# A change to a kernel

A Trainium2 kernel in raw Bass. Each change is traced through the code before it is run; then its result is given, and at the end why.

## The inputs

From the reference program:

~~~python
D_MODEL = 1024
BATCH = 1
SEQ = 256
DEPTH = 2
DEC_BATCH = 8
DEC_SEQ = 8
PAST_LEN = 2048
PAGE_SIZE = 128
N_META = 16
GDN_HEADS = 4
GDN_DK = 128
GDN_DV = 128
GDN_QK_W = GDN_HEADS * GDN_DK
GDN_V_W = GDN_HEADS * GDN_DV
GDN_CONV = 4
GDN_CONV_CH = 2 * GDN_QK_W + GDN_V_W
CHUNK = 64
SC_CH = D_MODEL - GDN_V_W
SC_CONV = 3
D_FF = 2816
NORM_EPS = 1e-6
L2_EPS = 1e-6
OFF_Q = 0
OFF_K = OFF_Q + GDN_QK_W
OFF_V = OFF_K + GDN_QK_W
OFF_Z = OFF_V + GDN_V_W
OFF_BETA = OFF_Z + GDN_V_W
OFF_A = OFF_BETA + GDN_HEADS
OFF_B = OFF_A + GDN_HEADS
OFF_C = OFF_B + SC_CH
OFF_H = OFF_C + SC_CH
PROJ_W = OFF_H + SC_CH
kernel_name = "hymba_gdn_shortconv_macaron_step"
_drawn_inputs = setup_inputs
def setup_inputs(seed: int = 0) -> dict:
    key = jax.random.key(seed)
    ks = jax.random.split(key, 20)
    nrm = jax.random.normal
    dt = jnp.exp(jax.random.uniform(ks[9], (DEPTH, GDN_HEADS), minval=math.log(1e-3), maxval=math.log(1e-1)))
    return {
        "x_prompt": nrm(ks[0], (BATCH, SEQ, D_MODEL), jnp.float32),
        "x_sample": nrm(ks[1], (DEC_BATCH, DEC_SEQ, D_MODEL), jnp.float32),
        "state_gdn": 0.1 * nrm(ks[2], (DEPTH, DEC_BATCH, GDN_HEADS, GDN_DK, GDN_DV), jnp.float32),
        "cache_gdn_conv": nrm(ks[3], (DEPTH, DEC_BATCH, GDN_CONV - 1, GDN_CONV_CH), jnp.float32),
        "cache_sconv": nrm(ks[4], (DEPTH, DEC_BATCH, SC_CONV - 1, SC_CH), jnp.float32),
        "meta_tokens": nrm(ks[5], (N_META, D_MODEL), jnp.float32),
        "w_in": nrm(ks[6], (DEPTH, D_MODEL, PROJ_W), jnp.float32) * D_MODEL ** -0.5,
        "w_out": nrm(ks[7], (DEPTH, D_MODEL, D_MODEL), jnp.float32) * D_MODEL ** -0.5,
        "conv_gdn": nrm(ks[8], (DEPTH, GDN_CONV, GDN_CONV_CH), jnp.float32) * GDN_CONV ** -0.5,
        "conv_sc": nrm(ks[10], (DEPTH, SC_CONV, SC_CH), jnp.float32) * SC_CONV ** -0.5,
        "a_log": jnp.log(jax.random.uniform(ks[11], (DEPTH, GDN_HEADS), minval=1.0, maxval=16.0)),
        "dt_bias": dt + jnp.log(-jnp.expm1(-dt)),
        "gdn_norm": 1.0 + 0.01 * nrm(ks[12], (DEPTH, GDN_DV), jnp.float32),
        "norm_gains": 1.0 + 0.01 * nrm(ks[13], (DEPTH, 6, D_MODEL), jnp.float32),
        "ffn1_gate": nrm(ks[14], (DEPTH, D_MODEL, D_FF), jnp.float32) * D_MODEL ** -0.5,
        "ffn1_up": nrm(ks[15], (DEPTH, D_MODEL, D_FF), jnp.float32) * D_MODEL ** -0.5,
        "ffn1_down": nrm(ks[16], (DEPTH, D_FF, D_MODEL), jnp.float32) * D_FF ** -0.5,
        "ffn2_gate": nrm(ks[17], (DEPTH, D_MODEL, D_FF), jnp.float32) * D_MODEL ** -0.5,
        "ffn2_up": nrm(ks[18], (DEPTH, D_MODEL, D_FF), jnp.float32) * D_MODEL ** -0.5,
        "ffn2_down": nrm(ks[19], (DEPTH, D_FF, D_MODEL), jnp.float32) * D_FF ** -0.5,
    }
def setup_inputs(seed=0):
    import zlib
    import numpy as np
    out = dict(_drawn_inputs(seed))
    spreads = {}
    factors = {}
    for name, (base, spread) in spreads.items():
        noise = np.random.default_rng([zlib.crc32(name.encode()), seed]).standard_normal(out[name].shape)
        drawn = base * np.exp(spread * noise) if base else spread * noise
        out[name] = jnp.asarray(drawn.astype(out[name].dtype))
    for name, factor in factors.items():
        out[name] = (out[name] * factor).astype(out[name].dtype)
    return out
~~~

## The kernel

This version passes the check below. Parts that the changes do not touch are left out, as marked.

~~~python
import itertools
from contextlib import ExitStack
import numpy as np
import concourse.bass as bass
from concourse import mybir
F32 = mybir.dt.float32
F32R = mybir.dt.float32r
ALU = mybir.AluOpType
ACT = mybir.ActivationFunctionType
AXIS = mybir.AxisListType
P = 128
DEPTH = 2
D_MODEL = 1024
KT = D_MODEL // P
HEADS = 4
N_PROMPT, N_META = 256, 16
SEQS, SEQ_T = 8, 8
N_SAMPLE = SEQS * SEQ_T
# ... lines 19 to 21 left out
C_TILE = 2
# ... lines 23 to 33 left out
G_LEN, S_LEN = G_SEQ0 + SEQS * G_STEP, S_SEQ0 + SEQS * S_STEP
N_UP, N_DOWN, N_IN, N_OUT = FT, 2 * KT, 14, 4
# ... lines 36 to 54 left out
SMALL_MASKS = ["pair", "ident", "lv2", "lv4", "lv8", "lv8_meta", "lv16"]
LEVELS = {0: [2, 4, 8, 16, 32, 64], 1: [2, 4, 8, 16, 32, 64], 2: [2, 4, 8]}
ORDER = [2, 0, 1]
PARTS = 3
PART_KT = [(0, 3), (3, 6), (6, KT)]
LAG = 2
PER_SLOT = 2
NO_PRODUCTS = ("unit", "nt", "o_inv", "o_low", "spread", "key_hi", "key_lo", "key_twin", "val_hi", "val_lo", "val_twin", "mirror", "place", "o_scale")
# ... lines 63 to 69 stand in the diff
for n in range(4):
    TILES += [("c", n), ("h", n)]
TILE_OF = {tile: i for i, tile in enumerate(TILES)}
HALVED = {c for c in range(CHUNKS) if not any(at <= c < at + N_DOWN for at in AT_DOWN)}
PIECE = list(itertools.accumulate([2 if c in HALVED else 1 for c in range(CHUNKS)], initial=0))
def end_of_chunk(c):
    if c < AT_IN:
        return c
# ... lines 78 to 82 left out
def delta_stages():
    after = {("kst",): [(("vt", C_TILE), LAG)]}
    for n, t in enumerate(ORDER):
# ... lines 86 to 89 left out
        for m in levels:
            after["x", t, m] = [(("nt", t), 1) if m == 2 else (("y", t, m // 2), LAG)]
            if m == SQUARE:
                after["place", t] = [(("mirror", t, m // 2), 1)]
            if m == 2 * SQUARE:
                after["x", t, m].append((("place", t), 1))
                after["yt", t, m] = [(("x", t, m), LAG)]
                continue
            after["y", t, m] = [(("x", t, m), LAG)]
# ... lines 99 to 106 left out
        read = ("ks", t) if n > 0 else ("kst",)
# ... lines 108 to 118 left out
    for half in range(2):
# ... lines 120 to 126 left out
    for k, (h, half) in enumerate(pairs):
# ... lines 128 to 137 left out
def mixer_steps():
    tiles, first = 2 * N_IN, 4
    end = (tiles - first) * PARTS
    steps = [("entry",), ("gate_rows",), ("evac", 0), ("evac", 1), ("gate_read",), ("tap", 0), ("tap", 1)]
    slot_work = [[] for _ in range(end)]
# ... lines 143 to 155 left out
    for i in range(2 * HEADS):
# ... lines 157 to 159 left out
        slot_work[rows_at[i]].append(("sq_sum", i))
        if i + 2 < 2 * HEADS and rows_at[i] >= (conv_at[i + 2] + 2 if i + 2 in conv_at else 0):
            slot_work[rows_at[i]].append(("sq", i + 2))
            sq_at[i + 2] = rows_at[i]
    for i, at in conv_at.items():
        slot_work[at] += [("tap", tile[i]), ("conv", tile[i])]
        slot_work[at + 1].append(("silu", tile[i]))
        if i < 2 * HEADS and sq_at[i] > rows_at[i - 2]:
            slot_work[sq_at[i]].append(("sq", i))
    scores_at = rows_at[2 * HEADS - 1] + 1
    slot_work[scores_at].append(("norms",))
    for n, t in enumerate(ORDER):
        slot_work[scores_at + 2 * n].append(("qk", t))
        slot_work[scores_at + 2 * n + 1].append(("kk", t))
    for i in range(QKV_T + 4, tiles - 1):
        if (i - QKV_T - 8) % 2:
            slot_work[(i + 1 - first) * PARTS] += [("tap", i), ("conv", i)]
    for n in range(4):
        at = (TILE_OF["z", n] + 1 - first) * PARTS
        slot_work[max(at, gates_at + 4)].append(("silu", TILE_OF["z", n]))
    silu_end = conv_at[QKV_T - 1] + 1
    slot_work[silu_end + 1].append(("key_norms",))
    for i in range(first, tiles - 1):
        if i % 2:
            at = (i + 1 - first) * PARTS
            slot_work[at].insert(0, ("hi", i // 2, 0))
# ... lines 186 to 193 stand in the diff
    after = delta_stages()
    followers = {name: [] for name in after}
    for name, before in after.items():
        for other, lag in before:
# ... lines 198 to 204 stand in the diff
        return max([path(other) + max(lag, 1) for other, lag in followers[name]], default=0)
    left = sorted(after, key=lambda name: -path(name))
    at = {}
    def fill(now):
        chosen, products = [], 0
        for name in list(left):
            if products + (name[0] not in NO_PRODUCTS) <= PER_SLOT and now >= earliest.get(name, 0) and \
                    all(other in at and at[other] + lag <= now for other, lag in after[name]):
                chosen.append([name])
# ... lines 214 to 218 left out
    for now in range(end):
        i, p = first + now // PARTS, now % PARTS
        steps.append(("part", i, p))
        if p == PARTS - 1:
            steps.append(("evac", i))
        fillers = fill(now)
        ahead = [work for work in fillers[:1] if work[0][0] not in BEHIND]
        steps += sum(ahead, []) + slot_work[now] + sum(fillers[len(ahead):], [])
    now, tail = end, [("finish",)]
    while left:
        assert now < end + 20
        steps += sum(fill(now), [])
        if tail:
            steps.append(tail.pop())
        now += 1
    steps += tail + [("out_o", 0), ("out_o", 1), ("out_o", 2), ("out", 0), ("out", 1), ("out_o", 3)]
    return steps + [("out", m) for m in range(2, KT)]
# ... lines 236 to 242 stand in the diff
    for step in mixer_steps():
        if step[0] in EVACUATED_BY and step != ("o", C_TILE):
            order.append(step)
            engine = EVACUATED_BY[step[0]]
            left_psum[step] = (engine, n[engine])
            n[engine] += 1
    return order, left_psum, n
class Signal:
    def __init__(self, sem, per_layer=0, by=1):
        self.sem, self.per, self.by = sem, per_layer, by
    def at(self, n, layer=0):
        return (layer * self.per + n + 1) * self.by
class Chain:
    def __init__(self, engine, sem):
        self.engine, self.sem, self.n = engine, sem, 0
    def step(self, ins):
        ins.then_inc(self.sem, 1)
        self.n += 1
        self.engine.wait_ge(self.sem, self.n)
def decoder_trunk(nc, io):
    ctx = ExitStack()
    with ctx:
# ... lines 265 to 273 left out
        def sb(name, shape, dt=F32):
            return place(name, shape, dt, region(size(shape)))
        def stack(at, *specs):
            out = []
            for name, shape, dt in specs:
                out.append(place(name, shape, dt, at))
                at += (size(shape) + 31) // 32 * 32
            return out, at
        X = sb("X", [P, KT, T])
        XH = sb("XH", [P, KT, TP], F32R)
        XL = sb("XL", [P, KT, TP], F32R)
# ... lines 285 to 287 left out
        WH = [sb(f"WH{i}", [P, A_LEN], F32R) for i in range(SLOTS)]
        W8R = sb("W8R", [P, KT * 8])
        W8X = sb("W8X", [P, KT, 4 * HEADS], F32R)
        SEQ_S = sb("SEQ_S", [P, SEQS, HEADS, P])
        PR_S = sb("PR_S", [P, HEADS, P])
        PAR_ALL = sb("PAR_ALL", [P, DEPTH, N_PAR])
        HALF_G = sb("HALF_G", [P, DEPTH, 2, KT])
        EPSC = sb("EPSC", [P, 2])
        HIST_G = sb("HIST_G", [P, DEPTH, QKV_T, SEQS, G_HIST])
        HIST_S = sb("HIST_S", [P, DEPTH, 4, SEQS, S_HIST])
# ... lines 298 to 303 stand in the diff
        sq_at = region(3 * TP * 4)
        (SQX0, SQX1, ACCY), sq_end = stack(sq_at, ("SQX0", [P, TP], F32), ("SQX1", [P, TP], F32), ("ACCY", [P, TP], F32))
        (XM0, XM1), xm_end = stack(sq_at, ("XM0", [P, HEADS, P], F32), ("XM1", [P, HEADS, P], F32))
        SQX = [SQX0, SQX1]
        assert xm_end <= sq_end - (TP - T) * 4
        SQY = [sb(f"SQY{i}", [P, TP]) for i in range(2)]
        ACCX = sb("ACCX", [P, TP])
        TMP = [sb(f"TMP{i}", [P, T]) for i in range(2)]
        RC = sb("RC", [P, 4, TT])
        NEW_G = sb("NEW_G", [P, QKV_T, 1 + SEQS, G_HIST])
        NEW_S = sb("NEW_S", [P, 4, 1 + SEQS, S_HIST])
        TOK = sb("TOK", [P, 16, TT, HEADS])
        B8 = sb("B8", [P, TT, 2 * HEADS])
        NEG_A = sb("NEG_A", [P, DEPTH, HEADS])
        SEQ_EL = sb("SEQ_EL", [P, HEADS, SEQS + 1])
        SEQ_GB = sb("SEQ_GB", [P, HEADS, SEQS + 1])
        SSQ = sb("SSQ", [P, TT, 2 * HEADS])
# ... lines 321 to 324 left out
        (EXT,), at = stack(e_end - size([P, 2 * HEADS, G_LEN]), ("EXT", [P, QKV_T, G_LEN], F32))
        (OH, _, OL), _ = stack(at, ("OH", [P, HEADS, TP], F32R), ("OV", [P, HEADS, TP], F32),
                                  ("OL", [P, HEADS, TP], F32R))
        (QKV, UEXT, ZS, BY, QKM), at = stack(
            at, ("QKV", [P, QKV_T, TP], F32), ("UEXT", [P, 4, S_LEN], F32), ("ZS", [P, HEADS, T], F32),
            ("BY", [P, 4, T], F32), ("QKM", [P, TT, HEADS, P], F32))
# ... lines 331 to 348 left out
        (VS, CV0, CV1, RB2), at = stack(g_at, ("VS", [P, TT, HEADS, P], F32), ("CV0", [P, G_LEN], F32),
                                   ("CV1", [P, G_LEN], F32), ("RB2", [P, T], F32))
# ... lines 351 to 356 left out
        (DA, EGB, KST), at = stack(y_at, ("DA", [P, TT, HEADS, P], F32), ("EGB", [P, HEADS, P], F32),
                                   ("KST", [P, HEADS, P], F32))
# ... lines 359 to 365 left out
        NVP = DA
        PS = ctx.enter_context(nc.psum_tensor("PS", [P, 8, 512], F32))
        GROUP_ORDER, LEFT_PSUM, N_EVAC = delta_groups()
        GROUP_INDEX = {name: n for n, name in enumerate(GROUP_ORDER)}
        def sig(name, per, by=1):
            return Signal(ctx.enter_context(nc.semaphore(name)), per, by)
        def sem(name):
            return ctx.enter_context(nc.semaphore(name))
# ... lines 374 to 377 left out
        y_done = sig("y_done", KT // 2)
        raw_in = [[sig(f"raw_in{i}_{half}", 0, 16) for half in range(2)] for i in range(SLOTS)]
        w8_in, states_in = sig("w8_in", 1, 16), sig("states_in", 1, 16)
        w8_hi, w8_lo = sig("w8_hi", 1), sig("w8_lo", 1)
        split_hi, split_lo = sig("split_hi", PIECE[-1]), sig("split_lo", PIECE[-1])
        products, first_cols = sig("products", PRODUCTS), sig("first_cols", 2)
        x_hi, x_lo, x_sq, x_new = (sig(n, 3 * KT) for n in ("x_hi", "x_lo", "x_sq", "x_new"))
        y_copied, y_sq, y_scaled = (sig(n, 3 * KT) for n in ("y_copied", "y_sq", "y_scaled"))
        x_acc, y_acc = sig("x_acc", 3), sig("y_acc", 3 * (KT - 1))
        x_cols, x_root, x_inv, x_rows, x_rb = (sig(n, 3) for n in ("x_cols", "x_root", "x_inv", "x_rows", "x_rb"))
        y_cols, y_root, y_inv, y_rows = (sig(n, 3) for n in ("y_cols", "y_root", "y_inv", "y_rows"))
        gate_scaled, up_scaled, silu_done, h_full, h_hi, h_lo = (
            sig(n, 2 * FT) for n in ("gate_scaled", "up_scaled", "silu_done", "h_full", "h_hi", "h_lo"))
        hist_set = sig("hist_set", 1)
        proj_read = sig("proj_read", 2 * N_IN)
        tap0, conv_done = sig("tap0", QKV_T + 4), sig("conv_done", QKV_T)
        act_out = sig("act_out", QKV_T + 4)
        qk_sq, sq_summed = sig("qk_sq", 2 * HEADS), sig("sq_summed", 2 * HEADS)
# ... lines 396 to 402 stand in the diff
        to_act, to_dve = sig("to_act", 3 + TT), sig("to_dve", 1 + TT)
        gate_g = sig("gate_g", 1)
        dd_raw, dd_exp = sig("dd_raw", TT), sig("dd_exp", TT)
        pair_set, turned = sig("pair_set", TT), sig("turned", TT)
        mirrored = sig("mirrored", sum(m < SQUARE for levels in LEVELS.values() for m in levels))
        inverse_blank, placed = sig("inverse_blank", 1), sig("placed", C_TILE)
        filled = sig("filled", len(GROUP_ORDER))
        evac = {"dve": sig("evac_dve", N_EVAC["dve"]), "act": sig("evac_act", N_EVAC["act"])}
        kst_zero = sig("kst_zero", 1)
        seq_spread = sig("seq_spread", 2 * HEADS)
        key_hi, key_lo, key_twin = sig("key_hi", 2), sig("key_lo", 2), sig("key_twin", 2)
        val_hi, val_lo, val_twin = sig("val_hi", 2), sig("val_lo", 2), sig("val_twin", 2)
        o_inv, o_full, o_scaled = sig("o_inv", TT), sig("o_full", 1), sig("o_scaled", C_TILE)
        states_out, hist_out = sig("states_out", 2, 16), sig("hist_out", 2, 16)
        out_sem = sem("out_sem")
        chain_dve, chain_act = sem("chain_dve"), sem("chain_act")
        def mask(name, width=P):
            return MK[:, MASKS.index(name), 0:width]
# ... lines 421 to 428 left out
        def bank(i):
            return PS[:, i, :]
        def heads_bank(name):
            return PS[:, 5 + GROUP_INDEX[name] % 3, :].rearrange("p (h n) -> p h n", h=HEADS)
# ... lines 433 to 445 left out
        P16 = PS[:, 4, 0:48].rearrange("p (t c) -> p t c", t=TT)
        CUM = PS[:, 5 + GROUP_INDEX["cum",] % 3, :]
# ... lines 448 to 450 left out
        QK_COLS = PS[:, 4, 48:72].rearrange("p (t c) -> p t c", t=TT)
        O_COLS = PS[:, 4, 72:72 + HEADS]
        Y_COLS, X_COLS = PS[:, 7, 400:400 + TT], PS[:, 6, 400:400 + TT]
        Y_ROWS, X_ROWS = PS[:, 7, 0:TP], PS[:, 6, 0:TP]
        (BETA, G, GC, EG, NEG_EG, KTS, EL, NK, CK, WQ, RO, T0, T1, T2, T3, T4) = (TOK[:, i, :, :] for i in range(16))
        def qT(cols):
            return QKV[:, 0:HEADS, cols]
        def kT(cols):
            return QKV[:, HEADS:2 * HEADS, cols]
        def vT(cols):
            return QKV[:, 2 * HEADS:3 * HEADS, cols]
        def tcols(t):
            return slice(t * P, (t + 1) * P)
# ... lines 464 to 467 left out
            return PAR_ALL[:, layer, at:at + 1]
        def proj_bank(i):
            return i if i < 4 else 7 if i == 4 else (i - 5) % 3
        def up_bank(c, half):
            return 2 * (c % 3) + half
        def down_bank(m):
            return 2 + m % 4
# ... lines 475 to 481 stand in the diff
        def quad(n):
            return slice(n * QUAD, (n + 1) * QUAD)
        KEY_HI, KEY_LO = [(0, 1), (0, 1)], [(2, 3), (2, 3)]
        VAL_HI, VAL_LO = [(0, 2), (1, 3)], [(1, 3), (0, 2)]
        SILUS = [TILES[step[1]] for step in STEPS if step[0] == "silu"]
        program = ctx.enter_context(nc.Block())
        def slot_of(layer, c):
# ... lines 489 to 495 left out
        def piece(c, half):
            return slice(half * A_LEN // 2, (half + 1) * A_LEN // 2) if c in HALVED else slice(0, chunk_length(c))
# ... lines 498 to 502 left out
        def tokens(f):
            return T if f < 2 * DEPTH - 1 else N_PROMPT + N_SAMPLE
        def mixed(layer):
            return T if layer < DEPTH - 1 else N_PROMPT + N_SAMPLE
        def tile_tokens(layer, i):
            return mixed(layer) if TILES[i][0] in ("z", "b") else T
        def silu_of(kind, n, layer):
            return act_out.at(SILUS.index((kind, n)), layer)
# ... lines 511 to 515 left out
        def _(sp):
# ... lines 517 to 524 left out
            def load_half(layer, c, half):
                slot, cols = slot_of(layer, c), piece(c, half)
                sp.dma_start(RAW[slot][:, cols], source(layer, c)[:, cols]).then_inc(raw_in[slot][half].sem, 16)
            def load(layer, c):
                if (layer, c) >= (0, SLOTS):
                    old = ahead(layer, c, -SLOTS) if c >= SLOTS else (layer - 1, c - SLOTS + CHUNKS)
                    if old[1] in LAST_BUT_ONE:
                        sp.wait_ge(first_cols.sem, first_cols.at(LAST_BUT_ONE.index(old[1]), old[0]))
# ... lines 533 to 552 left out
            for layer in range(DEPTH):
                for c in range(CHUNKS):
# ... lines 555 to 567 left out
                    if c == 8:
                        if layer > 0:
                            sp.wait_ge(states_out.sem, states_out.at(1, layer - 1))
                        sp.dma_start(SEQ_S[:, :, :, :], io["states"][layer]).then_inc(states_in.sem, 16)
                    if (layer, c) >= (0, SLOTS):
                        load(layer, c)
            for g in range(KT // 2):
                sp.wait_ge(y_done.sem, y_done.at(g))
                own = slice(2 * g, 2 * g + 2)
                sp.dma_start(io["y"][:, own, :], X[:, own, 0:N_PROMPT + N_SAMPLE]).then_inc(out_sem, 16)
            sp.wait_ge(out_sem, 16 * KT // 2)
        @program.gpsimd
        def _(pool):
# ... lines 581 to 586 left out
            for layer in range(DEPTH):
# ... lines 588 to 597 left out
                pool.memset(KST[:, :, :], 0.0).then_inc(kst_zero.sem, 1)
                if layer > 0:
                    pool.wait_ge(hist_out.sem, hist_out.at(1, layer - 1))
                for step in STEPS:
                    what, t = step[0], step[-1]
                    if what == "evac" and TILES[t][0] == "qkv":
                        n = TILES[t][1]
                        pool.wait_ge(proj_read.sem, proj_read.at(t, layer))
# ... lines 606 to 619 left out
                    elif what == "evac" and TILES[t][0] == "h":
                        n = TILES[t][1]
                        pool.wait_ge(proj_read.sem, proj_read.at(t, layer))
# ... lines 623 to 631 left out
                pool.dma_start(io["state_s"][layer], SEQ_S[:, :, :, :]).then_inc(states_out.sem, 16)
# ... lines 633 to 635 left out
        def _(act):
            ch = Chain(act, chain_act)
            def split_high(layer, c, half):
                if layer == DEPTH:
                    return
                slot, cols = slot_of(layer, c), piece(c, half)
                act.wait_ge(*landed(layer, c, half))
                act.activation(WH[slot][:, cols], RAW[slot][:, cols], ACT.Copy).then_inc(split_hi.sem, 1)
# ... lines 644 to 647 left out
            def x_high(layer, j, m):
# ... lines 649 to 655 left out
                act.activation(XH[:, m, 0:T], X[:, m, :], ACT.Copy, scale=gain(layer, j, 0, m)).then_inc(x_hi.sem, 1)
            def x_square(layer, j, m):
                act.activation(SQ8[:, m, :], X[:, m, :], ACT.Square).then_inc(x_sq.sem, 1)
# ... lines 659 to 678 left out
            def out_tile(layer, j, m, b, n, done, ps, acc_value):
# ... lines 680 to 682 left out
                act.activation(SQY[b][:, 0:n], ps[:, 0:n], ACT.Square).then_inc(y_sq.sem, 1)
                scale = gain(layer, j, 1, m) if (layer, j) == (DEPTH - 1, 2) else 1.0
                act.activation(hidden(Y, m, n), ps[:, 0:n], ACT.Copy, scale=scale).then_inc(y_copied.sem, 1)
# ... lines 686 to 693 left out
            def ffn(layer, s):
                j, n = 2 * s, tokens(2 * layer + s)
                act.preload_act_table(ACT.Silu)
                def up_tile(c, k):
# ... lines 698 to 700 left out
                    act.activation(hidden(HH, c, n), HF[k][:, 0:n], ACT.Copy).then_inc(h_hi.sem, 1)
# ... lines 702 to 716 left out
            def tap0_of(layer, i):
# ... lines 718 to 720 left out
                act.wait_ge(proj_read.sem, proj_read.at(i, layer))
# ... lines 722 to 734 left out
            def silu(layer, i):
                kind, n = TILES[i]
                if kind == "z":
                    act.wait_ge(proj_read.sem, proj_read.at(i, layer))
                    act.activation(ZS[:, n, 0:mixed(layer)], ZS[:, n, 0:mixed(layer)], ACT.Silu).then_inc(act_out.sem, 1)
                elif kind == "qkv":
# ... lines 741 to 744 left out
                    act.activation(seqs(QKV[:, n, N_PROMPT:N_PROMPT + N_SAMPLE]),
                                   seqs(cv[:, G_SEQ0:])[:, :, 0:SEQ_T], ACT.Silu).then_inc(act_out.sem, 1)
            def evacuated(ins):
                ins.then_inc(evac["act"].sem, 1)
            def group(name, layer):
                act.wait_ge(filled.sem, filled.at(GROUP_INDEX[name], layer))
                return heads_bank(name)
# ... lines 752 to 756 left out
            def mixer(layer):
                act.preload_act_table(ACT.Exp)
                for step in STEPS:
# ... lines 760 to 766 left out
                    elif what == "sq":
# ... lines 768 to 770 left out
                        act.activation(SQX[t % 2][:, :], QKV[:, t, :], ACT.Square).then_inc(qk_sq.sem, 1)
# ... lines 772 to 782 left out
                    elif what == "cum":
                        act.wait_ge(filled.sem, filled.at(GROUP_INDEX[step], layer))
# ... lines 785 to 799 left out
                    elif what == "kt":
                        act.wait_ge(evac["act"].sem, evac["act"].at(LEFT_PSUM["cum",][1], layer))
                        if t != C_TILE:
                            act.wait_ge(filled.sem, filled.at(GROUP_INDEX["x", t, LEVELS[t][-1]], layer))
                        scaled_copy(KTL[:, t, :, :], step, layer, KTS[:, t, :])
                    elif what == "place":
                        act.wait_ge(inverse_blank.sem, inverse_blank.at(0, layer))
                        act.wait_ge(mirrored.sem, mirrored.at(NTH["mirror", t, SQUARE // 2], layer))
                        for b in range(2):
                            act.activation(N64[t][block(b), :, block(b)], NB[t][block(b), :, :], ACT.Copy)
                        for b in (3, 2, 1, 0):
                            ins = act.activation(MI[block(b), t, :, block(b)], MB[t][block(b), :, :], ACT.Copy)
                        ins.then_inc(placed.sem, 1)
                    elif what == "key_hi":
                        if t == 0:
                            act.wait_ge(filled.sem, filled.at(GROUP_INDEX["y", C_TILE, LEVELS[C_TILE][-1]], layer))
                        else:
                            act.wait_ge(filled.sem, filled.at(GROUP_INDEX["kst",], layer))
                        act.wait_ge(evac["act"].sem, evac["act"].at(LEFT_PSUM["kt", C_TILE][1], layer))
                        for q in sorted(KEY_HI[t], key=lambda q: q != t):
                            ins = act.activation(KSP[t][quad(q), :, :], KTL[quad(t), C_TILE, :, :], ACT.Copy)
                        ins.then_inc(key_hi.sem, 1)
                    elif what == "key_twin":
                        act.wait_ge(key_lo.sem, key_lo.at(NTH["key_lo", t], layer))
                        one, two = KEY_LO[t]
                        act.activation(KSP[t][quad(two), :, :], KSP[t][quad(one), :, :].bitcast(F32),
                                       ACT.Copy).then_inc(key_twin.sem, 1)
                    elif what == "val_hi":
                        act.wait_ge(evac["dve"].sem, evac["dve"].at(LEFT_PSUM["nv", C_TILE][1], layer))
                        for q in VAL_HI[t]:
                            ins = act.activation(VSP[t][quad(q), :, :], NVP[quad(t), C_TILE, :, :], ACT.Copy)
                        ins.then_inc(val_hi.sem, 1)
                    elif what == "val_twin":
                        act.wait_ge(val_lo.sem, val_lo.at(NTH["val_lo", t], layer))
# ... lines 834 to 847 stand in the diff
                    elif what == "o_cols":
                        act.wait_ge(to_act.sem, to_act.at(3 + NTH[step], layer))
                        act.activation(T1[:, t, :], T0[:, t, :], ACT.Sqrt).then_inc(to_dve.sem, 1)
                    elif what == "o_scale":
                        act.wait_ge(o_inv.sem, o_inv.at(NTH["o_inv", t], layer))
                        own = kT(tcols(t))
                        for h in range(HEADS):
                            ins = act.activation(own[:, h, :], own[:, h, :], ACT.Copy, scale=RO[:, t, h:h + 1])
                        ins.then_inc(o_scaled.sem, 1)
                    elif what == "rob":
# ... lines 858 to 861 left out
                        cols = slice(t * P, min((t + 1) * P, mixed(layer)))
                        act.activation(OH[:, :, cols], kT(cols), ACT.Copy).then_inc(o_hi.sem, 1)
                    elif what == "finish":
# ... lines 865 to 868 left out
                        act.activation(XH[:, HEADS:KT - 1, 0:n], BY[:, 0:3, 0:n], ACT.Copy).then_inc(mix_hi.sem, 1)
                        act.wait_ge(mix_y.sem, mix_y.at(3, layer))
                        act.activation(XH[:, KT - 1, 0:n], BY[:, 3, 0:n], ACT.Copy).then_inc(mix_hi.sem, 1)
                    elif what == "out":
# ... lines 873 to 875 left out
                        out_tile(layer, 1, m, m % 2, mixed(layer), products.at(PR_OUT + m, layer), PS[:, OUT_BANK[m % 4], :],
# ... lines 877 to 898 left out
            for layer in range(DEPTH):
# ... lines 900 to 903 left out
                act.activation(W8X[:, :, 0:2 * HEADS], W8R[:, :].rearrange("p (k c) -> p k c", k=KT),
                               ACT.Copy).then_inc(w8_hi.sem, 1)
# ... lines 906 to 912 left out
        def _(dve):
            ch = Chain(dve, chain_dve)
            def split_low(layer, c, half):
                if layer == DEPTH:
                    return
                slot, cols = slot_of(layer, c), piece(c, half)
# ... lines 919 to 929 left out
            def x_sum(layer, j):
# ... lines 931 to 933 left out
                dve.tensor_tensor(ACCX[:, 0:T], SQ8[:, 0, :], SQ8[:, 1, :], ALU.add).then_inc(x_acc.sem, 1)
# ... lines 935 to 951 left out
            def boundary(layer, j):
# ... lines 953 to 964 left out
                def add(m):
                    dve.wait_ge(y_scaled.sem, y_scaled.at(j * KT + m, layer))
                    dve.tensor_tensor(X[:, m, 0:n], X[:, m, 0:n], TMP[m % 2][:, 0:n], ALU.add).then_inc(x_new.sem, 1)
                if nxt[0] == DEPTH:
                    for g in range(KT // 2):
                        own = slice(2 * g, 2 * g + 2)
# ... lines 971 to 973 left out
                        dve.tensor_tensor(X[:, own, 0:n], X[:, own, 0:n], Y[:, own, 0:n], ALU.add).then_inc(y_done.sem, 1)
# ... lines 975 to 1000 left out
            def ffn(layer, s):
                j, n = 2 * s, tokens(2 * layer + s)
                def up_tile(c, k):
                    dve.wait_ge(products.sem, products.at(PR_UP[s] + c, layer))
                    dve.tensor_tensor(GR[k][:, 0:n], PS[:, up_bank(c, 0), 0:n], RB[:, 0:n], ALU.mult).then_inc(gate_scaled.sem, 1)
                    dve.tensor_tensor(UR[k][:, 0:n], PS[:, up_bank(c, 1), 0:n], RB[:, 0:n], ALU.mult).then_inc(up_scaled.sem, 1)
# ... lines 1007 to 1055 left out
            def projected(layer, i):
                kind, n = TILES[i]
                ps, own = PS[:, proj_bank(i), :], tile_tokens(layer, i)
# ... lines 1059 to 1068 left out
                else:
                    dve.wait_ge(proj_read.sem, proj_read.at(i - 1, layer))
                    ins = spread(UEXT[:, n, :], S_HIST, S_SEQ0, S_STEP, ps, TMP[n % 2])
                ins.then_inc(proj_read.sem, 1)
            def group(name, layer):
                dve.wait_ge(filled.sem, filled.at(GROUP_INDEX[name], layer))
                return heads_bank(name)
            def evacuated(ins):
                ins.then_inc(evac["dve"].sem, 1)
            def own(name, layer):
                dve.wait_ge(evac["dve"].sem, evac["dve"].at(LEFT_PSUM[name][1], layer))
            def act_group(name, layer):
                dve.wait_ge(evac["act"].sem, evac["act"].at(LEFT_PSUM[name][1], layer))
            def mixer(layer):
                for step in STEPS:
# ... lines 1084 to 1090 left out
                    elif what == "gate_read":
                        dve.wait_ge(filled.sem, filled.at(GROUP_INDEX["gate_rows",], layer))
# ... lines 1093 to 1114 left out
                    elif what == "cum":
                        dve.wait_ge(filled.sem, filled.at(GROUP_INDEX[step], layer))
# ... lines 1117 to 1134 left out
                    elif what == "qk":
                        group(step, layer)
                        act_group(("gb", t), layer)
                        dve.tensor_tensor(qT(tcols(t)), qT(tcols(t)), QKM[:, t, :, :], ALU.mult).then_inc(q_decayed.sem, 1)
                        dve.wait_ge(q_decayed.sem, q_decayed.at(NTH[step], layer))
# ... lines 1140 to 1203 left out
                    elif what == "st":
# ... lines 1205 to 1209 left out
                        else:
                            for h in range(HEADS):
                                ins = dve.scalar_tensor_tensor(PR_S[:, h, :], PR_S[:, h, :], EL[:, t, h:h + 1], st[:, h, :],
                                                               ALU.mult, ALU.add)
                        evacuated(ins)
# ... lines 1215 to 1218 left out
                    elif what == "val_lo":
                        dve.wait_ge(val_hi.sem, val_hi.at(NTH["val_hi", t], layer))
                        dve.tensor_tensor(VSP[t][quad(VAL_LO[t][0]), :, :], NVP[quad(t), C_TILE, :, :],
                                          VSP[t][quad(t), :, :].bitcast(F32), ALU.subtract).then_inc(val_lo.sem, 1)
                    elif what == "spread":
# ... lines 1224 to 1228 left out
                        if NTH[step] == 0:
                            dve.wait_ge(seq_out.sem, seq_out.at(0, layer))
                        if NTH[step] >= 2:
                            dve.wait_ge(filled.sem, filled.at(GROUP_INDEX[SEQ_NAMES[NTH[step] - 2]], layer))
                        dve.tensor_tensor(buf[:, :, :], per_seq, which, ALU.mult).then_inc(seq_spread.sem, 1)
                    elif what == "sn":
                        _, h, half = step
                        sn = group(step, layer)
                        for q in range(4):
                            s = 4 * half + q
# ... lines 1239 to 1244 stand in the diff
                            sums = O_COLS
                        else:
                            act_group(("o", t), layer)
                            sums = T2[:, t, :]
                            ch.step(dve.reduce_sum(sums, vT(tcols(t)), AXIS.X))
                        dve.scalar_tensor_tensor(T0[:, t, :], sums, 1.0 / P, WQ[:, t, :],
                                                 ALU.mult, ALU.add).then_inc(to_act.sem, 1)
# ... lines 1252 to 1254 left out
                    elif what == "rob":
                        cols = slice(t * P, min((t + 1) * P, mixed(layer)))
                        n = cols.stop - cols.start
                        rob = group(step, layer)
                        if t != C_TILE:
                            dve.wait_ge(act_out.sem, silu_of("z", HEADS - 1, layer))
                            evacuated(dve.scalar_tensor_tensor(kT(cols), rob, PAR_ALL[:, layer, C_GN:C_GN + 1], ZS[:, :, cols],
                                                               ALU.mult, ALU.mult))
                            continue
                        dve.wait_ge(seq_copied.sem, seq_copied.at(0, layer))
                        ins = dve.scalar_tensor_tensor(kT(cols), kT(cols), PAR_ALL[:, layer, C_GN:C_GN + 1], rob[:, :, 0:n],
                                                       ALU.mult, ALU.mult)
                        evacuated(ins)
                        own(step, layer)
                        dve.wait_ge(act_out.sem, silu_of("z", HEADS - 1, layer))
                        dve.tensor_tensor(kT(cols), kT(cols), ZS[:, :, cols], ALU.mult).then_inc(o_full.sem, 1)
                    elif what == "o_low":
                        cols = slice(t * P, min((t + 1) * P, mixed(layer)))
# ... lines 1273 to 1325 left out
        def _(pe):
# ... lines 1327 to 1337 left out
            def rows(col, out):
# ... lines 1339 to 1346 left out
            def x_rows_out(layer, j):
                pe.wait_ge(x_inv.sem, x_inv.at(j, layer))
                rows(RC[:, 3, :], X_ROWS).then_inc(x_rows.sem, 1)
# ... lines 1350 to 1437 left out
            def out_norm(layer, j):
# ... lines 1439 to 1450 left out
                rows(RC[:, 1, :], Y_ROWS).then_inc(y_rows.sem, 1)
                if not last:
                    keep_busy(7)
            def evacuated(name, layer):
                engine, count = LEFT_PSUM[name]
                pe.wait_ge(evac[engine].sem, evac[engine].at(count, layer))
            def bank_free(name, layer):
                index = GROUP_INDEX[name]
                if index >= 3:
                    evacuated(GROUP_ORDER[index - 3], layer)
                if index == 2:
                    pe.wait_ge(proj_read.sem, proj_read.at(4, layer))
            def per_head_products(name, layer, lhsT, rhs, transpose=False):
                bank_free(name, layer)
                out = heads_bank(name)
                for h in range(HEADS):
                    if transpose:
                        ins = pe.transpose(out[:, h, :], lhsT(h), mask("ident"))
                    else:
                        ins = pe.matmul(out[:, h, :], lhsT(h), rhs(h), start=True, stop=True)
                ins.then_inc(filled.sem, 1)
            def seq_scores(step, layer, rhs):
# ... lines 1473 to 1477 left out
                ins.then_inc(filled.sem, 1)
# ... lines 1479 to 1483 left out
            def mixer(layer):
# ... lines 1485 to 1488 left out
                for step in STEPS:
# ... lines 1490 to 1492 left out
                    elif what == "part":
# ... lines 1494 to 1496 left out
                        if part == 0:
                            if i > 4:
                                pe.wait_ge(proj_read.sem, proj_read.at(i - 5 if i < 8 else i - 3, layer))
# ... lines 1500 to 1512 left out
                    elif what == "gate_rows":
# ... lines 1514 to 1526 left out
                        ins.then_inc(filled.sem, 1)
# ... lines 1528 to 1532 left out
                    elif what == "cum":
# ... lines 1534 to 1540 left out
                        ins.then_inc(filled.sem, 1)
# ... lines 1542 to 1558 left out
                    elif what == "x":
# ... lines 1560 to 1579 left out
                        ins.then_inc(filled.sem, 1)
                    elif what == "y":
                        _, t, m = step
                        evacuated(("x", t, m), layer)
                        if m > 2:
                            mirror_made(t, m // 2)
                        bank_free(step, layer)
                        out = heads_bank(step)
                        for h in range(HEADS):
                            if m == SQUARE:
# ... lines 1590 to 1593 left out
                            else:
                                for b in range(P // SQUARE):
                                    ins = pe.matmul(out[block(b), h, 0:SQUARE // 2], MB[t][block(b), h, :],
                                                    XB[t][block(b), h, 0:SQUARE // 2], start=True, stop=True)
                        ins.then_inc(filled.sem, 1)
                    elif what == "yt":
                        _, t, m = step
                        evacuated(("x", t, m), layer)
                        bank_free(step, layer)
                        for h in range(HEADS):
                            ins = pe.matmul(heads_bank(step)[0:m, h, 0:m], XB[t][m:P, h, 0:m], MI[m:P, t, h, m:P],
                                            start=True, stop=True)
# ... lines 1606 to 1638 stand in the diff
                        per_head_products(step, layer, lambda h: kT(tcols(t))[:, h, :], lambda h: PR_S[:, h, :])
                    elif what == "nv":
                        evacuated(("kst",) if t == C_TILE else ("ks", t), layer)
                        if t == C_TILE:
                            mirror_made(t, LEVELS[t][-1])
                            bank_free(step, layer)
                            for h in range(HEADS):
                                for b in range(P // SQUARE):
                                    ins = pe.matmul(heads_bank(step)[block(b), h, :], MB[t][block(b), h, :], VS[block(b), t, h, :],
                                                    start=True, stop=True)
                            ins.then_inc(filled.sem, 1)
                        else:
                            evacuated(("yt", t, LEVELS[t][-1]), layer)
                            per_head_products(step, layer, lambda h: MI[:, t, h, :], lambda h: VS[:, t, h, :])
                    elif what == "st":
                        evacuated(("nv", t), layer)
                        evacuated(("kt", t), layer)
                        part = slice(META_AT, META_AT + N_META) if t == C_TILE else slice(0, P)
                        per_head_products(step, layer, lambda h: KTL[part, t, h, :], lambda h: NVP[part, t, h, :])
                    elif what == "o" and t != C_TILE:
                        evacuated(("nv", t), layer)
                        pe.wait_ge(q_decayed.sem, q_decayed.at(ORDER.index(t), layer))
                        evacuated(("qk", t), layer)
                        bank_free(step, layer)
                        out = heads_bank(step)
                        for h in range(HEADS):
                            pe.matmul(out[:, h, :], QKM[:, t, h, :], NVP[:, t, h, :], start=True, stop=False)
                            ins = pe.matmul(out[:, h, :], qT(tcols(t))[:, h, :], PR_S[:, h, :], start=False, stop=True)
                        ins.then_inc(filled.sem, 1)
                    elif what == "sn":
# ... lines 1669 to 1672 left out
                        pe.matmul(heads_bank(step), KSP[half][:, h, :], SEQ_BUF[NTH[step] % 2][:, :, :],
                                  start=True, stop=True).then_inc(filled.sem, 1)
                    elif what == "o_cols" and t == C_TILE:
                        pe.wait_ge(seq_copied.sem, seq_copied.at(0, layer))
# ... lines 1677 to 1687 left out
                    elif what == "out_o":
# ... lines 1689 to 1692 left out
                        if m < 3:
                            pe.wait_ge(proj_read.sem, proj_read.at(2 * N_IN - 3 + m, layer))
                        else:
                            pe.wait_ge(seq_copied.sem, seq_copied.at(0, layer))
# ... lines 1697 to 1722 left out
def constants():
    at = np.arange(P)
# ... lines 1725 to 1742 left out
    for n, name in enumerate(SMALL_MASKS):
# ... lines 1744 to 1746 left out
        cols = j if width == SQUARE else j // m * 2 * m + j % m
# ... lines 1748 to 1808 left out
~~~

## The check

Each version is built for the chip and then run in the instruction-level simulator with its race detector on. The run must end, and the outputs must be finite and agree with the reference within bounds. A version can fail by a data race, a semaphore race, a deadlock, NaN or inf, wrong values, a read of memory that it has not written, or a refusal by the build. The simulator fills memory that was never written with NaN and refuses most reads of bytes that still belong to an earlier tile. The race detector takes semaphore waits and drains, with what follows from them, as order. Queue order serves between TensorE's matmuls and transposes, except in the row-tile case below; on another engine it does not order a compute instruction's write after an earlier compute instruction's read, whatever the distance. It also counts as data races, when nothing orders them, two engines on one PSUM bank and 32-partition quadrant, reads included; two matmuls from different row tiles of one tiling mode into one bank and quadrant; and two Pool instructions in which different Q7 cores both read or both write the same 16 partitions, the cores being counted from each operand's start partition. A wait on an engine's compute instruction covers its earlier compute instructions. Most reads of SBUF or PSUM bytes last written under another tensor's name are refused, padding included.

## Change 1, to the kernel above

~~~diff
--- before.py
+++ after.py
@@ -63,7 +63,6 @@
 SQUARE = 32
 BEHIND = ("rob", "o_inv", "o_low", "o_scale")
 QUAD = 32
-READS = 2 * HEADS
 READ_AT, OUT_AT = 35, 49
 TILES = [("qkv", n) for n in range(6)] + [("z", 0), ("qkv", 6), ("qkv", 7), ("z", 1), ("qkv", 8), ("z", 2), ("qkv", 9), ("z", 3),
                                          ("qkv", 10), ("qkv", 11)] + [("b", n) for n in range(4)]
@@ -186,8 +185,9 @@
             slot_work[at + 1].insert(0, ("hi", i // 2, 1))
             slot_work[at + 1].append(("lo", i // 2, 0))
             slot_work[at + 2].append(("lo", i // 2, 1))
-    for n in range(READS):
-        slot_work[READ_AT + n].append(("read", n))
+    for half in range(2):
+        slot_work[READ_AT + 3 * half].append(("rd", half))
+        slot_work[READ_AT + 3 * half + 2].append(("rdt", half))
     slot_work[OUT_AT].append(("oC",))
     slot_work[end - 3].append(("hi", N_IN - 1, 0))
     slot_work[end - 2] += [("lo", N_IN - 1, 0), ("hi", N_IN - 1, 1)]
@@ -198,7 +198,7 @@
             followers[other].append((name, lag))
     earliest = {("vt", t): silu_end + 3 for t in ORDER}
     earliest.update({("unit", t): scores_at + 2 * n + 2 for n, t in enumerate(ORDER)})
-    earliest["kst",] = READ_AT + READS - 1 + LAG
+    earliest["kst",] = READ_AT + 5 + LAG
     earliest["o", C_TILE] = OUT_AT + 1
     latest = {("nv", C_TILE): OUT_AT - LAG}
     def path(name):
@@ -236,7 +236,7 @@
 EVACUATED_BY = {
     "gate_rows": "dve", "cum": "act", "gb": "act", "qk": "dve", "kk": "dve", "vt": "act", "x": "dve", "y": "dve",
     "yt": "dve", "kt": "act", "kst": "dve", "nv": "dve", "ks": "dve", "o": "act", "st": "dve", "rob": "dve",
-    "sn": "dve",
+    "sn": "dve", "rd": "act", "rdt": "act",
 }
 def delta_groups():
     order, left_psum, n = [], {}, {"dve": 0, "act": 0}
@@ -298,6 +298,8 @@
         GATE_P = sb("GATE_P", [P, DEPTH, 2, HEADS])
         MK = sb("MK", [P, len(MASKS), P])
         SMK = sb("SMK", [P, len(SMALL_MASKS), SQUARE])
+        RDS = sb("RDS", [P, HEADS, P])
+        QS = sb("QS", [P, HEADS, N_SAMPLE])
         IND = sb("IND", [P, SEQS + 1])
         IND4 = sb("IND4", [P, SEQS // 2])
         RB = sb("RB", [P, T])
@@ -396,7 +398,7 @@
         mix_y, mix_hi, mix_lo = sig("mix_y", 4), sig("mix_hi", 2), sig("mix_lo", 2)
         o_hi, o_lo = sig("o_hi", TT), sig("o_lo", TT)
         q_decayed = sig("q_decayed", TT)
-        seq_read, seq_keys, seq_out = sig("seq_read", 1), sig("seq_keys", 1), sig("seq_out", 1)
+        seq_out, seq_added = sig("seq_out", 1), sig("seq_added", 1)
         new_hist, qk_hist = sig("new_hist", 2), sig("qk_hist", 1)
         key_norm, seq_copied = sig("key_norm", 1), sig("seq_copied", 1)
         small = sig("small", 2)
@@ -475,7 +477,6 @@
         STEPS = mixer_steps()
         SEQ_G = SEQ_GB[:, :, :]
         SEQ_READ = PS[:, 3, :].rearrange("p (h n) -> p h n", h=HEADS)
-        READ_QK = PS[:, 3, :].rearrange("p (h two n) -> p h two n", h=HEADS, two=2)
         NTH = {step: sum(other[0] == step[0] for other in STEPS[:n]) for n, step in enumerate(STEPS)}
         SEQ_NAMES = [name for name in GROUP_ORDER if name[0] == "sn"]
         SEQ_BUF = [SB0, SB1]
@@ -834,14 +835,25 @@
                         one, two = VAL_LO[t]
                         act.activation(VSP[t][quad(two), :, :], VSP[t][quad(one), :, :].bitcast(F32),
                                        ACT.Copy).then_inc(val_twin.sem, 1)
-                    elif what == "read" and t == READS - 1:
-                        act.wait_ge(seq_read.sem, seq_read.at(0, layer))
-                        act.wait_ge(kst_zero.sem, kst_zero.at(0, layer))
-                        act.activation(KST[:, :, 0:N_SAMPLE], READ_QK[:, :, 1, :], ACT.Copy).then_inc(seq_keys.sem, 1)
+                    elif what == "rd":
+                        rows = group(step, layer)
+                        if t == 1:
+                            act.wait_ge(filled.sem, filled.at(GROUP_INDEX["rdt", 0], layer))
+                        evacuated(act.activation(RDS[:, :, :], rows, ACT.Copy))
+                    elif what == "rdt":
+                        by_seq = group(step, layer).rearrange("p h (c n) -> p h c n", n=SQUARE)
+                        own = slice(t * N_SAMPLE // 2, (t + 1) * N_SAMPLE // 2)
+                        if t == 0:
+                            act.wait_ge(kst_zero.sem, kst_zero.at(0, layer))
+                        act.activation(KST[:, :, own].rearrange("p h (c n) -> p h c n", n=SEQ_T), by_seq[:, :, :, SEQ_T:2 * SEQ_T],
+                                       ACT.Copy)
+                        evacuated(act.activation(QS[:, :, own].rearrange("p h (c n) -> p h c n", n=SEQ_T),
+                                                 by_seq[:, :, :, 0:SEQ_T], ACT.Copy))
                     elif what == "o" and t == C_TILE:
                         act.wait_ge(seq_out.sem, seq_out.at(0, layer))
-                        act.activation(kT(tcols(t)), SEQ_READ, ACT.Copy)
-                        act.activation(vT(tcols(t)), SEQ_READ, ACT.Square).then_inc(seq_copied.sem, 1)
+                        ch.step(act.activation(kT(tcols(t))[:, :, N_SAMPLE:], SEQ_READ[:, :, N_SAMPLE:], ACT.Copy))
+                        act.wait_ge(seq_added.sem, seq_added.at(0, layer))
+                        act.activation(vT(tcols(t)), kT(tcols(t)), ACT.Square).then_inc(seq_copied.sem, 1)
                     elif what == "o":
                         act.activation(kT(tcols(t)), group(step, layer), ACT.Copy)
                         evacuated(act.activation(vT(tcols(t)), heads_bank(step), ACT.Square))
@@ -1239,6 +1251,11 @@
                             ins = dve.scalar_tensor_tensor(SEQ_S[:, s, h, :], SEQ_S[:, s, h, :], SEQ_EL[:, h, s:s + 1],
                                                            sn[:, q, :], ALU.mult, ALU.add)
                         evacuated(ins)
+                    elif what == "o" and t == C_TILE:
+                        dve.wait_ge(seq_out.sem, seq_out.at(0, layer))
+                        act_group(("rdt", 1), layer)
+                        sample = kT(tcols(t))[:, :, 0:N_SAMPLE]
+                        dve.tensor_tensor(sample, SEQ_READ[:, :, 0:N_SAMPLE], QS[:, :, :], ALU.add).then_inc(seq_added.sem, 1)
                     elif what == "o_cols":
                         if t == C_TILE:
                             dve.wait_ge(small.sem, small.at(1, layer))
@@ -1606,33 +1623,31 @@
                         ins.then_inc(filled.sem, 1)
                     elif what == "kt":
                         per_head_products(step, layer, lambda h: kT(tcols(t))[:, h, :], None, transpose=True)
-                    elif what == "read":
-                        h, half = t // 2, t % 2
+                    elif what == "rd":
                         if t == 0:
                             pe.wait_ge(states_in.sem, states_in.at(0, layer))
-                            pe.wait_ge(proj_read.sem, proj_read.at(3, layer))
                             pe.wait_ge(q_decayed.sem, q_decayed.at(ORDER.index(C_TILE), layer))
-                        for s in range(half * SEQS // 2, (half + 1) * SEQS // 2):
-                            own = slice(s * SEQ_T, (s + 1) * SEQ_T)
-                            cols = slice(N_PROMPT + s * SEQ_T, N_PROMPT + (s + 1) * SEQ_T)
-                            ins = pe.matmul(READ_QK[:, h, :, own], SEQ_S[:, s, h, :], QKV[:, h:2 * HEADS:HEADS, cols],
-                                            start=(h == 0 and s == 0), stop=(h == HEADS - 1 and s == SEQS - 1))
-                        if t == READS - 1:
-                            ins.then_inc(seq_read.sem, 1)
+                        bank_free(step, layer)
+                        for h in range(HEADS):
+                            for c in range(SEQS // 2):
+                                n = t * SEQS // 2 + c
+                                cols = slice(N_PROMPT + n * SEQ_T, N_PROMPT + (n + 1) * SEQ_T)
+                                ins = pe.matmul(heads_bank(step)[c * SQUARE:c * SQUARE + 2 * SEQ_T, h, :],
+                                                QKV[:, h:2 * HEADS:HEADS, cols], SEQ_S[:, n, h, :], start=True, stop=True)
+                        ins.then_inc(filled.sem, 1)
+                    elif what == "rdt":
+                        evacuated(("rd", t), layer)
+                        per_head_products(step, layer, lambda h: RDS[:, h, :], None, transpose=True)
                     elif what == "oC":
                         t = C_TILE
-                        pe.wait_ge(seq_keys.sem, seq_keys.at(0, layer))
+                        pe.wait_ge(proj_read.sem, proj_read.at(3, layer))
                         evacuated(("nv", t), layer)
                         evacuated(("qk", t), layer)
                         for h in range(HEADS):
-                            pe.matmul(SEQ_READ[:, h, 0:N_SAMPLE], NVP[:, t, h, :], QKM[:, t, h, 0:N_SAMPLE],
-                                      start=False, stop=True, skip_group_check=True)
-                        for h in range(HEADS):
-                            ins = pe.matmul(SEQ_READ[:, h, N_SAMPLE:], NVP[:, t, h, :], QKM[:, t, h, N_SAMPLE:],
-                                            start=True, stop=True)
+                            ins = pe.matmul(SEQ_READ[:, h, :], NVP[:, t, h, :], QKM[:, t, h, :], start=True, stop=True)
                         ins.then_inc(seq_out.sem, 1)
                     elif what == "kst":
-                        pe.wait_ge(seq_keys.sem, seq_keys.at(0, layer))
+                        evacuated(("rdt", 1), layer)
                         per_head_products(step, layer, lambda h: KST[:, h, :], None, transpose=True)
                     elif what == "ks":
                         evacuated(("st", ORDER[ORDER.index(t) - 1]), layer)
~~~

### Trace

1. Hunks in order.
- `READS` goes.
- Eight `("read", n)` steps at slots 35 to 42 become `("rd", 0)` at 35, `("rdt", 0)` at 37, `("rd", 1)` at 38 and `("rdt", 1)` at 40.
- `earliest["kst",]` becomes 35 + 5 + LAG = 42 (it was 35 + 7 + 2 = 44).
- `EVACUATED_BY` gains `rd` and `rdt`, both "act", so both enter `GROUP_ORDER` and take banks 5 to 7.
- New SBUF tensors: `RDS` [128, 4, 128] and `QS` [128, 4, 64].
- Semaphores `seq_read` and `seq_keys` go; `seq_added` arrives with 1 per layer.
- The `READ_QK` view of bank 3 goes.
- ACT: new `rd` and `rdt` branches; `o` of C_TILE is split.
- DVE: new `o` branch for C_TILE, which reads bank 3 and `QS` and writes `kT`.
- PE: `rd`, `rdt`, a changed `oC`, and a changed wait in `kst`.

2. Do the group counts agree? `delta_groups` walks the steps in order, appends each `rd` and `rdt`, and raises `n["act"]`. PE gives one `filled` increment for each of the four. ACT gives one `evac["act"]` increment each: `evacuated(act.activation(RDS...))` in `rd`, and in `rdt` only the `QS` copy carries it. The `KST` copy just before it is an earlier ACT instruction, so a wait on the `QS` copy covers both. `filled` and `evac` are sized from the same list, so the layer 1 values follow.

3. Are the `rd` matmuls legal, and is the arithmetic right? For t=0, c=0, h=0 the output is partitions 0:16, columns 0:128. The stationary operand is `QKV[:, 0:8:4, 256:264]`, which is [128, 2, 8] and so 16 columns: eight of q, then eight of k. The moving operand is `SEQ_S[:, 0, 0, :]`, 128 columns. A middle trip, t=0, c=2, writes partitions 64:80 for sequence 2. The last, t=1, c=3, h=3, writes partitions 96:112 with n=7 and cols 312:320. Outputs start at 0/32/64/96, which are column tiles; the PSUM page of the Trainium skill lets different column tiles share a bank on disjoint partitions. All use the same 128 rows, so no two row tiles meet. Each has `start=True` and nothing accumulates, so cleared bits harm no sum.

4. ACT copies the whole bank to `RDS`, though `rd` wrote only 16 partitions of each quadrant. Could the other 16 be NaN? The bank is one of 5 to 7 under the single name `PS`. Before slot 35 those banks rotate through earlier groups such as `qk` and `kk`, with three tiles each. The PE lines that fill those are left out, but the `kt` form, `per_head_products`, fills all 128 partitions and 512 columns. Stale finite rows pass through the transpose into columns 16:32 of each 32, and `by_seq[:, :, :, 0:SEQ_T]` and `SEQ_T:2 * SEQ_T` never touch those. No failure is shown here; a small residue rests on unseen lines.

5. Does the layout come out right? `RDS` row c*32+m transposes to column c*32+m with dv on partitions. `rearrange("p h (c n) -> p h c n", n=32)` gives c from 0 to 3. For t=0, `own` is 0:32; for t=1, 32:64. Columns 0:8 are q and go to `QS`; 8:16 are k and go to `KST`. The old `READ_QK[:, h, two, own]` held dv on partitions in the same way. Values match.

6. Is `RDS` overwritten too early? `rd` 1 on ACT waits `filled` of `("rdt", 0)`, the PE read. In layer 1, `rd` 0 follows ACT's own wait for `("rdt", 1)` of layer 0. `rdt` on PE waits `evacuated(("rd", t))`. `KST` is zeroed by Pool, and ACT waits `kst_zero` at t=0; PE's `kst` waits `evacuated(("rdt", 1))`. Columns 64:128 come from the memset, covered transitively. The `QS` reader on DVE has `act_group(("rdt", 1), layer)`. The layer 1 write of `QS` lies behind ACT's `seq_added` wait in layer 0. These hold.

7. Bank 3: `oC` now waits `proj_read.at(3)`, which the removed `read` used to do, and writes with `start=True`. The four matmuls fill all 512 columns, and the final one increments `seq_out`.

8. Who reads bank 3 after `seq_out`? ACT: `act.wait_ge(seq_out.sem, ...)`, then `ch.step(act.activation(kT(tcols(t))[:, :, N_SAMPLE:], SEQ_READ[:, :, N_SAMPLE:], ACT.Copy))`. DVE: `dve.wait_ge(seq_out.sem, ...)`, `act_group(("rdt", 1), layer)`, then `dve.tensor_tensor(sample, SEQ_READ[:, :, 0:N_SAMPLE], QS[:, :, :], ALU.add)`. `SEQ_READ` is `PS[:, 3, :]`, all 128 partitions: ACT takes columns 64:128 of each head, DVE 0:64. That is the same bank and all four quadrants, on two engines.

9. Is there an order between those two reads? DVE to ACT: `seq_added` is waited for after the ACT copy, before the Square, so it orders only the Square. ACT to DVE: `act_group(("rdt", 1))` names an ACT instruction from slot 40; the ACT copy belongs to `("o", C_TILE)`, at slot 50 or later (`earliest["o", C_TILE] = OUT_AT + 1`). Its only increment goes to `chain_act`, which in the printed lines only ACT waits on. `seq_copied` comes after both. So nothing orders them. The PSUM page of the Trainium skill says collisions go by bank and quadrant, at disjoint columns too, and a ScalarE read against a VectorE read raises one. The check counts reads as well. The old code had both bank-3 reads on ACT alone. This is a fault.

10. Remaining places. The DVE write of `kT` sample columns against PE reads: the `rd` matmuls precede `oC` on PE, covered by `seq_out`. ACT's Square reads `kT` after its own chain step and after `seq_added`. No cycle: DVE's waits name earlier ACT and PE work. SBUF grows by 2048 + 1024 bytes per partition; the total cannot be formed.

11. Weighing: the pair in step 9 has no ordering edge under any schedule, and it occurs in layer 0. The stale rows and the space are only possibilities. Forecast: the race detector reports ACT and DVE on PSUM bank 3 at the C_TILE `o` step.

Verdict before the run: it fails with a data race (chance of passing: 4 in 100).

### Result

The version was refused by the build.

~~~text
AssertionError: matmul: the stationary operand (lhsT) lowers to [[4608, 128], [1536, 2], [1, 8]], which must be a [K, M] pattern with exactly one free dimension (got 3 dims including the partition dim); slice or rearrange lhsT so its free dims merge (the compiler back end: "RHS AP can only have one free dimension")
  line 1815, in kernel: decoder_trunk(nc, io)
  line 1342, in decoder_trunk: @program.tensor
  line 1734, in _: mixer(layer)
  line 1635, in mixer: ins = pe.matmul(heads_bank(step)[c * SQUARE:c * SQUARE + 2 * SEQ_T, h, :],
~~~

## Trying a fix

The build refuses the `rd` matmul because its stationary operand `QKV[:, h:2 * HEADS:HEADS, cols]` has two free dimensions. `QKV` is [128, 12, 384], so a partition row is 4608 elements; the q and k tiles of one head lie 4 * 384 = 1536 apart, and each gives 8 tokens: [1536, 2], [1, 8]. No single step walks both runs. The change set this off by moving that slice from the moving side to the stationary side. A second matmul for k cannot start at partition 8 of a quadrant, so in this layout q and k have to be packed side by side beforehand. ACT can do it: half 0 in `RDS` before its results arrive, half 1 in `QS`, with the q results then going to the spent sample columns of q. Trace step 9 holds too: ACT and DVE both read bank 3 after `seq_out` with no order, so ACT alone should empty it and DVE add in SBUF.

~~~diff
--- before.py
+++ after.py
@@ -399,5 +399,5 @@
         o_hi, o_lo = sig("o_hi", TT), sig("o_lo", TT)
         q_decayed = sig("q_decayed", TT)
-        seq_out, seq_added = sig("seq_out", 1), sig("seq_added", 1)
+        seq_out, seq_added, seq_ready = sig("seq_out", 1), sig("seq_added", 1), sig("seq_ready", 2)
         new_hist, qk_hist = sig("new_hist", 2), sig("qk_hist", 1)
         key_norm, seq_copied = sig("key_norm", 1), sig("seq_copied", 1)
@@ -837,4 +837,13 @@
                                        ACT.Copy).then_inc(val_twin.sem, 1)
                     elif what == "rd":
+                        if t == 0:
+                            act.wait_ge(q_decayed.sem, q_decayed.at(ORDER.index(C_TILE), layer))
+                            for half, packed in enumerate((RDS[:, :, 0:N_SAMPLE], QS[:, :, :])):
+                                pairs = packed.rearrange("p h (c n) -> p h c n", n=2 * SEQ_T)
+                                cols = slice(N_PROMPT + half * N_SAMPLE // 2, N_PROMPT + (half + 1) * N_SAMPLE // 2)
+                                for two, source_of in enumerate((qT, kT)):
+                                    ins = act.activation(pairs[:, :, :, two * SEQ_T:(two + 1) * SEQ_T],
+                                                         source_of(cols).rearrange("p h (c n) -> p h c n", n=SEQ_T), ACT.Copy)
+                            ins.then_inc(seq_ready.sem, 1)
                         rows = group(step, layer)
                         if t == 1:
@@ -848,9 +857,9 @@
                         act.activation(KST[:, :, own].rearrange("p h (c n) -> p h c n", n=SEQ_T), by_seq[:, :, :, SEQ_T:2 * SEQ_T],
                                        ACT.Copy)
-                        evacuated(act.activation(QS[:, :, own].rearrange("p h (c n) -> p h c n", n=SEQ_T),
+                        evacuated(act.activation(qT(tcols(C_TILE))[:, :, own].rearrange("p h (c n) -> p h c n", n=SEQ_T),
                                                  by_seq[:, :, :, 0:SEQ_T], ACT.Copy))
                     elif what == "o" and t == C_TILE:
                         act.wait_ge(seq_out.sem, seq_out.at(0, layer))
-                        ch.step(act.activation(kT(tcols(t))[:, :, N_SAMPLE:], SEQ_READ[:, :, N_SAMPLE:], ACT.Copy))
+                        act.activation(kT(tcols(t)), SEQ_READ, ACT.Copy).then_inc(seq_ready.sem, 1)
                         act.wait_ge(seq_added.sem, seq_added.at(0, layer))
                         act.activation(vT(tcols(t)), kT(tcols(t)), ACT.Square).then_inc(seq_copied.sem, 1)
@@ -1253,8 +1262,8 @@
                         evacuated(ins)
                     elif what == "o" and t == C_TILE:
-                        dve.wait_ge(seq_out.sem, seq_out.at(0, layer))
+                        dve.wait_ge(seq_ready.sem, seq_ready.at(1, layer))
                         act_group(("rdt", 1), layer)
                         sample = kT(tcols(t))[:, :, 0:N_SAMPLE]
-                        dve.tensor_tensor(sample, SEQ_READ[:, :, 0:N_SAMPLE], QS[:, :, :], ALU.add).then_inc(seq_added.sem, 1)
+                        dve.tensor_tensor(sample, sample, qT(tcols(t))[:, :, 0:N_SAMPLE], ALU.add).then_inc(seq_added.sem, 1)
                     elif what == "o_cols":
                         if t == C_TILE:
@@ -1628,11 +1637,12 @@
                             pe.wait_ge(states_in.sem, states_in.at(0, layer))
                             pe.wait_ge(q_decayed.sem, q_decayed.at(ORDER.index(C_TILE), layer))
+                            pe.wait_ge(seq_ready.sem, seq_ready.at(0, layer))
                         bank_free(step, layer)
                         for h in range(HEADS):
                             for c in range(SEQS // 2):
                                 n = t * SEQS // 2 + c
-                                cols = slice(N_PROMPT + n * SEQ_T, N_PROMPT + (n + 1) * SEQ_T)
+                                packed = (RDS, QS)[t][:, h, c * 2 * SEQ_T:(c + 1) * 2 * SEQ_T]
                                 ins = pe.matmul(heads_bank(step)[c * SQUARE:c * SQUARE + 2 * SEQ_T, h, :],
-                                                QKV[:, h:2 * HEADS:HEADS, cols], SEQ_S[:, n, h, :], start=True, stop=True)
+                                                packed, SEQ_S[:, n, h, :], start=True, stop=True)
                         ins.then_inc(filled.sem, 1)
                     elif what == "rdt":
~~~

Each stationary operand becomes 16 adjacent elements, so the refusal goes. PE waits for the packing, and ACT overwrites `RDS` only after `filled` of `("rd", 0)`. `seq_ready` counts two per layer, in ACT order, and the second makes DVE wait for ACT's copy of bank 3. No SBUF is added. The remaining risks are a left-out reader of the q sample columns, a left-out writer of k, and stale rows in the `rd` banks. These look less likely than a clean run. Chance of passing: 72 in 100.

The patched version passed the check.

The pass confirms the packed operands and the handover of bank 3 together; neither was run alone, and the patched version was not run on a chip. That nobody reads the old q samples later was a guess at left-out lines, which the pass bears out. The patch cures the fault. It gives up the direct operand from `QKV` and DVE's add straight from bank 3, which now follows ACT's copy. `RDS` serves twice, for packed half 0 and then for the results; `QS` now holds only packed half 1.

## Why change 1 failed

The rule that decides comes from the build's message: the stationary operand is a [K, M] pattern with exactly one free dimension. The removed `read` code was free of it, because it passed the q and k slice third, as the moving operand, with `SEQ_S[:, s, h, :]` stationary.

The second fault, which no run reached, falls under the rule of trace step 9: two engines may not read one bank and quadrant without an order. Before the change both reads of bank 3 after `seq_out` were ACT's.

On a chip. The build refuses this version, so no program exists and nothing reaches a chip.

The trace in hindsight. Step 3 went wrong. It asked whether the `rd` matmuls were legal, described `QKV[:, 0:8:4, 256:264]` as "[128, 2, 8] and so 16 columns", and went on to column tiles and row tiles. It assumed without checking that a pattern with two free dimensions is as acceptable for the stationary operand as for the moving one. The swapped argument order in the diff showed the change of role.

The race of steps 8 and 9 was not run, as the build stopped first. The printed lines give those two reads no order, so the finding stands on the code; the patched version removes it together with the refusal, and no run shows it by itself. Even with that race real, a build refusal comes earlier, so the ranking in step 11 failed through step 3.

To carry over. When a change swaps the operands of a matmul, write out the lowered pattern of the new lhsT and check that its free dimensions merge into one; a slice that was fine as the moving operand may be refused as the stationary one.
